# A change to a kernel

A Trainium2 kernel in raw Bass. Each change is traced through the code before it is run; then its result is given, and at the end why.

## The inputs

From the reference program:

~~~python
D_MODEL = 1024
BATCH = 1
SEQ = 1024
DEPTH = 2
HEAD_DIM = 64
RET_HEADS = 8
NSA_HEADS = 8
NSA_KV_GROUPS = 2
NSA_GROUP_SIZE = NSA_HEADS // NSA_KV_GROUPS
RET_W = RET_HEADS * HEAD_DIM
NSA_W = NSA_HEADS * HEAD_DIM
NSA_KV_W = NSA_KV_GROUPS * HEAD_DIM
N_BRANCHES = 3
EVEN_IN_W = 4 * RET_W + NSA_W + 2 * N_BRANCHES * NSA_KV_W + NSA_HEADS * N_BRANCHES
RET_CHUNK = 128
CMP_STRIDE = 16
CMP_BLOCK = 2 * CMP_STRIDE
CMP_HIDDEN = 128
SEL_BLOCK = 64
TOP_N = 8
WINDOW = 256
NSA_QBLOCK = 64
CONV_WIDTH = 3
N_GROUPS = 4
EXPERTS_PER_GROUP = 8
N_EXPERTS = N_GROUPS * EXPERTS_PER_GROUP
TOP_K_IN_GROUP = 2
D_EXPERT = 256
MOE_ROW_BLOCK = 256
N_EVEN = (DEPTH + 1) // 2
N_ODD = DEPTH // 2
RMS_EPS = 1e-6
NEG_INF = -1e30
F32 = jnp.float32
kernel_name = "hybrid_retention_nsa_shortconv_hmoe"
_drawn_inputs = setup_inputs
def setup_inputs(seed: int = 0) -> dict:
    key = jax.random.key(seed)
    k = jax.random.split(key, 24)
    nrm = lambda kk, shape, sc: jax.random.normal(kk, shape, F32) * sc
    d = HEAD_DIM
    return {
        "x": nrm(k[0], (BATCH, SEQ, D_MODEL), 1.0),
        "mix_norm_g": 1.0 + nrm(k[1], (DEPTH, D_MODEL), 0.02),
        "ffn_norm_g": 1.0 + nrm(k[2], (DEPTH, D_MODEL), 0.02),
        "ev_w_in": nrm(k[3], (N_EVEN, D_MODEL, EVEN_IN_W), D_MODEL ** -0.5),
        "ev_cmp_pe": nrm(k[4], (N_EVEN, 2, CMP_BLOCK, d), 0.1),
        "ev_w_cmp1": nrm(k[5], (N_EVEN, 2, CMP_BLOCK * d, CMP_HIDDEN), (CMP_BLOCK * d) ** -0.5),
        "ev_w_cmp2": nrm(k[6], (N_EVEN, 2, CMP_HIDDEN, d), CMP_HIDDEN ** -0.5),
        "ev_q_norm_g": 1.0 + nrm(k[7], (N_EVEN, d), 0.02),
        "ev_k_norm_g": 1.0 + nrm(k[8], (N_EVEN, N_BRANCHES, d), 0.02),
        "ev_ret_norm_g": 1.0 + nrm(k[9], (N_EVEN, d), 0.02),
        "ev_w_out": nrm(k[10], (N_EVEN, RET_W + NSA_W, D_MODEL), (RET_W + NSA_W) ** -0.5),
        "od_w_in": nrm(k[11], (N_ODD, D_MODEL, 3 * D_MODEL), D_MODEL ** -0.5),
        "od_conv_w": nrm(k[12], (N_ODD, CONV_WIDTH, D_MODEL), CONV_WIDTH ** -0.5),
        "od_conv_b": nrm(k[13], (N_ODD, D_MODEL), 0.01),
        "od_w_out": nrm(k[14], (N_ODD, D_MODEL, D_MODEL), D_MODEL ** -0.5),
        "moe_wg_group": nrm(k[15], (DEPTH, D_MODEL, N_GROUPS), D_MODEL ** -0.5),
        "moe_bg_group": nrm(k[16], (DEPTH, N_GROUPS), 0.01),
        "moe_wg_expert": nrm(k[17], (DEPTH, D_MODEL, N_EXPERTS), D_MODEL ** -0.5),
        "moe_bg_expert": nrm(k[18], (DEPTH, N_EXPERTS), 0.01),
        "moe_w_gate": nrm(k[19], (DEPTH, N_EXPERTS, D_MODEL, D_EXPERT), D_MODEL ** -0.5),
        "moe_w_up": nrm(k[20], (DEPTH, N_EXPERTS, D_MODEL, D_EXPERT), D_MODEL ** -0.5),
        "moe_w_down": nrm(k[21], (DEPTH, N_EXPERTS, D_EXPERT, D_MODEL), D_EXPERT ** -0.5),
    }
def setup_inputs(seed=0):
    import zlib
    import numpy as np
    out = dict(_drawn_inputs(seed))
    spreads = {}
    factors = {'ev_q_norm_g': 3.473, 'ev_k_norm_g': 3.525, 'od_conv_b': 3.837, 'moe_bg_group': 3.819}
    for name, (base, spread) in spreads.items():
        noise = np.random.default_rng([zlib.crc32(name.encode()), seed]).standard_normal(out[name].shape)
        drawn = base * np.exp(spread * noise) if base else spread * noise
        out[name] = __import__('jax').numpy.asarray(drawn.astype(out[name].dtype))
    for name, factor in factors.items():
        out[name] = (out[name] * factor).astype(out[name].dtype)
    return out
~~~

## The kernel

This version passes the check below. Parts that the changes do not touch are left out, as marked.

~~~python
import numpy as np
import concourse.bass as bass
from concourse import mybir
from contextlib import ExitStack
F32 = mybir.dt.float32
F32R = mybir.dt.float32r
BF16 = mybir.dt.bfloat16
I32 = mybir.dt.int32
ALU = mybir.AluOpType
ACT = mybir.ActivationFunctionType
X = mybir.AxisListType.X
ds = bass.ds
P = 128
S = 1024
D = 1024
NT = S // P
KT = D // P
HD = 64
RH = 8
NH = 8
G = 2
R = NH // G
RET_W = RH * HD
NSA_W = NH * HD
KV_W = G * HD
N_BRANCH = 3
# ... lines 27 to 32 left out
NC_ = S // CMP_STRIDE
# ... lines 34 to 42 left out
COLS = 512
class Pool_:
    ENOUGH = 80
    used_up = []
    def __init__(self, nc, name, whole=False, clear=True):
        self.nc, self.name, self.ctx, self.used, self.whole, self.clear = nc, name, ExitStack(), [], whole, clear
        if whole:
            Pool_.used_up = []
    def __enter__(self):
        return self
    def __exit__(self, *a):
        Pool_.used_up.extend(self.used)
        if (self.whole or self.clear and len(Pool_.used_up) > self.ENOUGH) and a[0] is None:
            self.nc.clear_and_free_semaphores(Pool_.used_up)
            self.nc.all_engine_barrier()
            Pool_.used_up = []
        return self.ctx.__exit__(*a)
    def sb(self, name, shape, dt=F32):
        return self.ctx.enter_context(self.nc.sbuf_tensor(f"{self.name}_{name}", shape, dt))
    def ps(self, name, shape, dt=F32):
        return self.ctx.enter_context(self.nc.psum_tensor(f"{self.name}_{name}", shape, dt))
    def sem(self, name):
        self.used.append(self.nc.alloc_semaphore(f"{self.name}_{name}"))
        return self.used[-1]
    def sems(self, name, n=2):
        return [self.sem(f"{name}{j}") for j in range(n)]
def row_of(vec, n=P):
    return bass.AP(tensor=vec.tensor, offset=vec.offset, ap=[[0, n]] + [list(x) for x in vec.ap])
# ... lines 71 to 77 stand in the diff
        ps_t = m.ps("ps_t", [P, U, KT, P])
        loaded, mixed, stored = m.sems("loaded", U), m.sems("mixed", U), m.sems("stored", U)
        summed, root_ready, normed = m.sems("summed", U), m.sems("root_ready", U), m.sems("normed", U)
        transposed, hi_ready, lo_ready = m.sems("transposed", U), m.sems("hi_ready", U), m.sems("lo_ready", U)
        gain_loaded = m.sem("gain_loaded")
        apart = m.sem("apart")
        if gain is not None:
            gains = m.sb("gains", [P, D])
            xn = m.sb("xn", [P, U, D])
# ... lines 87 to 91 left out
        if mix is not None:
            slots, gates, mix_out, region = mix
            ya = region.mix_rows(U)
            expert_rows = (ya, xn)
        rows = xn if gain is not None else xin
        with nc.Block() as block:
            @block.sync
            def _(sp):
                if gain is not None:
                    sp.dma_start(gains[:], row_of(gain)).then_inc(gain_loaded, 16)
                with sp.Fori(0, NT // U) as i:
                    for u in range(U):
                        first, second = sp.snap((U * i + u) * P), sp.snap((U * i + u) * P + S)
                        stores = sp.snap(i * 16) if mix is not None else None
                        sp.wait_ge(transposed[u], i)
                        if mix is not None:
                            sp.sem_inc(apart, 1)
                            sp.wait_ge(stored[u], stores)
                        sp.dma_start(xin[:, u, :], src[ds(first, P), :]).then_inc(loaded[u], 16)
                        if mix is not None:
                            for c, row in enumerate((first, second)):
                                sp.dma_start(expert_rows[c][:, u, :], slots[ds(row, P), :]
                                             ).then_inc(loaded[u], 16)
                    for u in range(U):
                        first = sp.snap((U * i + u) * P)
# ... lines 117 to 124 stand in the diff
            @block.scalar
            def _(act):
                if gain is not None:
                    act.wait_ge(eps_ready, 1)
                with act.Fori(0, NT // U) as i:
                    if gain is not None:
                        for u in range(U):
                            if mix is None:
                                act.wait_ge(loaded[u], 16 * i + 16)
                            else:
                                act.wait_ge(mixed[u], i + 1)
# ... lines 136 to 140 left out
                            act.activation(root[:, u:u + 1], ssq[:, u:u + 1], ACT.Sqrt, bias=eps[:],
                                           scale=1.0 / D).then_inc(root_ready[u], 1)
                    for u in range(U):
                        act.wait_ge(transposed[u], i + 1)
                        act.activation(xT_hi[:, :, ds((U * i + u) * P, P)], ps_t[:, u, :, :],
                                       ACT.Copy).then_inc(hi_ready[u], 1)
# ... lines 147 to 176 left out
            def _(pe):
                with pe.Fori(0, NT // U) as i:
                    for u in range(U):
                        pe.wait_ge(*((normed[u], i + 1) if gain is not None else (loaded[u], 16 * i + 16)))
                        pe.wait_ge(*((lo_ready[u], i) if xT_lo is not None else (hi_ready[u], i)))
# ... lines 182 to 184 left out
class Region:
    def __init__(self, m):
        self.all = m.sb("region", [P, 2 * KT * COLS])
# ... lines 188 to 191 left out
    def mixer_rows(self):
        gate, qkv, nq = NT * RET_W, 2 * 3 * RET_W, 2 * NSA_W
# ... lines 194 to 196 left out
    def mix_rows(self, n):
        return self.all[:, 0:n * D].rearrange("p (u n) -> p u n", u=n)
    def gate_up(self):
        return self.all[:, 0:2 * KT * DE].rearrange("p (j k n) -> p j k n", j=2, k=KT)
    def down(self):
        return self.all[:, 2 * KT * DE:2 * KT * DE + DE // P * D].rearrange("p (k n) -> p k n", k=DE // P)
    def rows(self):
        return self.all[:, 2 * KT * DE + DE // P * D:].rearrange("p (e n) -> p e n", e=2)
class FirstWeights:
# ... lines 206 to 216 stand in the diff
    wide = [min(COLS, width - b * COLS) for b in range(n_blocks)]
    HALF = KT // 2
    XS, BANKS = 3, 4
    with Pool_(nc, name) as m:
        raw = [region.block(b) for b in range(2)]
        xT_hi, xT_lo = m.sb("xT_hi", [P, KT, S], F32R), m.sb("xT_lo", [P, KT, S], F32R)
        w_hi = m.sb("w_hi", [P, 2, KT, COLS], F32R)
        w_lo = m.sb("w_lo", [P, 2, KT, COLS], F32R)
        xin = m.sb("xin", [P, XS, D])
        xn = m.sb("xn", [P, 2, D])
        gains = m.sb("gains", [P, D])
        stage = m.sb("stage", [P, 4, COLS])
        eps = m.sb("eps", [P, 1])
        ssq, root, rstd = (m.sb(n, [P, NT]) for n in ("ssq", "root", "rstd"))
        ps_t = m.ps("ps_t", [P, 2, KT, P])
        ps = m.ps("ps", [P, BANKS, COLS])
        gain_loaded, eps_ready = m.sem("gain_loaded"), m.sem("eps_ready")
        x_loaded, raw_loaded = m.sems("x_loaded", XS), m.sems("raw_loaded", 4)
        summed, rooted, normed, turned, x_high, x_low = (
            m.sem(n) for n in ("summed", "rooted", "normed", "turned", "x_high", "x_low"))
        hi_ready, lo_ready = m.sems("hi_ready"), m.sems("lo_ready")
        multiplied, staged = m.sem("multiplied"), m.sem("staged")
        stage_stored = m.sems("stage_stored", 4)
        w_k = w.rearrange("(k p) n -> p k n", p=P)
        with nc.Block() as block:
# ... lines 242 to 266 left out
            def _(act):
                def high(b, c):
                    at, n = slice(c * HALF, (c + 1) * HALF), wide[b]
                    act.wait_ge(raw_loaded[2 * (b % 2) + c], 16 * (b // 2 + 1))
                    if b >= 2:
                        act.wait_ge(multiplied, (b - 1) * NT)
                    act.activation(w_hi[:, b % 2, at, 0:n], raw[b % 2][:, at, 0:n], ACT.Copy).then_inc(hi_ready[b % 2], 1)
# ... lines 274 to 311 left out
            def _(dve):
                def low(b, c):
                    at, n = slice(c * HALF, (c + 1) * HALF), wide[b]
                    dve.wait_ge(hi_ready[b % 2], 2 * (b // 2) + c + 1)
                    dve.tensor_tensor(w_lo[:, b % 2, at, 0:n], raw[b % 2][:, at, 0:n],
                                      w_hi[:, b % 2, at, 0:n].bitcast(F32), ALU.subtract).then_inc(lo_ready[b % 2], 1)
# ... lines 318 to 396 left out
class ExpertData:
    def __init__(self, m, w_gate, w_up, w_down, region):
        self.first_rows = region.rows()
        self.gu, self.down, self.xg = [region.gate_up()], [region.down()], [self.first_rows[:, e, :] for e in range(2)]
        self.gu_loaded, self.down_loaded = m.sems("gu_loaded", EXPERT_BUFFERS), m.sems("down_loaded", EXPERT_BUFFERS)
        self.w_gate, self.w_up, self.w_down = w_gate, w_up, w_down
# ... lines 403 to 409 left out
    def load_gate_up(self, sp, e, buffer):
        for j, src in enumerate((self.w_gate, self.w_up)):
            sp.dma_start(self.gu[buffer][:, j, :, :],
                         src[ds(e, 1), :, :].rearrange("a (p k) n -> p (a k) n", k=KT)).then_inc(self.gu_loaded[buffer], 16)
# ... lines 414 to 417 left out
class Lists:
    def __init__(self, m, table, xn_dram):
        self.idx = m.sb("idx", [P, NE, 2], I32)
        self.loaded = m.sem("idx_loaded")
        self.gathered = m.sems("gathered", EXPERT_BUFFERS)
        self.table = table.rearrange("(s e) c -> s e c", e=NE)
        self.xn_dram = xn_dram
    def load(self, pool, w):
        pool.dma_start(self.idx[:], self.table[ds(w * P, P), :, :]).then_inc(self.loaded, 16)
        pool.wait_ge(self.loaded, w * 16 + 16)
    def gather(self, pool, e, rows, last_token):
        pool.indirect_dma_start(
# ... lines 430 to 443 stand in the diff
        xn = m.sb("xn", [P, 2, D])
        hT = m.sb("hT", [P, 2, KT, P])
        gains = m.sb("gains", [P, D])
# ... lines 447 to 463 left out
        most_f = m.sb("most_f", [P, 1])
        ps_o = m.ps("ps_o", [P, 2, D])
# ... lines 466 to 472 stand in the diff
            m.sem(n) for n in ("multiplied", "h_ready", "summed", "rooted", "normed"))
        turned, hT_ready, logits, logits_out = (m.sem(n) for n in ("turned", "hT_ready", "logits", "logits_out"))
        wr_ready = m.sem("wr_ready")
        picked, counted, counts_out, dest_ready = (m.sem(n) for n in ("picked", "counted", "counts_out", "dest_ready"))
# ... lines 477 to 489 stand in the diff
                        sp.wait_ge(normed, t - RS + 1)
                        sp.wait_ge(turned, t - RS + 1)
                    sp.dma_start(h[:, t % RS, :], residual[t * P:(t + 1) * P, :]).then_inc(res_loaded[t % RS], 16)
                for t in range(RS):
                    load_residual(t)
                sp.dma_start(gains[:], row_of(gain)).then_inc(consts_loaded, 16)
                sp.dma_start(wr[:, :, 0:NG], w_group.rearrange("(k p) n -> p k n", p=P)).then_inc(consts_loaded, 16)
                sp.dma_start(wr[:, :, NG:NL], w_expert.rearrange("(k p) n -> p k n", p=P)).then_inc(consts_loaded, 16)
                sp.dma_start(gains_T[:], gain.rearrange("(k p) -> p k", p=P), allow_slow_non_contiguous=True
                             ).then_inc(consts_loaded, 16)
                sp.dma_start(bias[:, 0:NG], row_of(b_group)).then_inc(consts_loaded, 16)
                sp.dma_start(bias[:, NG:NL], row_of(b_expert)).then_inc(consts_loaded, 16)
                sp.wait_ge(filled, 1)
                sp.dma_start(table.rearrange("(p r) c -> p (r c)", p=P), nowhere[:]).then_inc(cleared, 16)
                for t in range(NT):
                    sp.wait_ge(h_ready, 2 * t + 2)
                    sp.dma_start(stream_out[t * P:(t + 1) * P, :], h[:, t % RS, :]).then_inc(h_stored[t % RS], 16)
                    sp.wait_ge(normed, t + 1)
                    sp.dma_start(xn_dram[t * P:(t + 1) * P, :], xn[:, t % 2, :]).then_inc(xn_stored[t % 2], 16)
                    if t + RS < NT:
                        load_residual(t + RS)
                    if t == 0:
                        sp.wait_ge(w_low, 2 * CB)
                        data.load_gate_up(sp, 0, 0)
                        data.load_down(sp, 0, 0)
                for s in range(RS):
                    sp.wait_ge(h_stored[s], 16 * len(range(s, NT, RS)))
# ... lines 517 to 519 left out
            def _(pool):
# ... lines 521 to 523 left out
                pool.tensor_copy(before_b[:], cst.before[:])
                pool.tensor_copy(ones_b[:], cst.ones[:]).then_inc(bf_ready, 1)
                last_token = pool.to_reg(S - 1)
                pool.wait_ge(w_low, 2 * CB)
# ... lines 528 to 543 left out
            def _(act):
                def high(p):
                    b, c = divmod(p, 2)
                    at = slice(c * HALF, (c + 1) * HALF)
                    act.wait_ge(raw_loaded[p], 16)
                    act.activation(w_hi[:, b, at, :], raw[b][:, at, :], ACT.Copy).then_inc(w_high, 1)
                def squares(t):
# ... lines 551 to 555 left out
                    act.activation(root[:, t:t + 1], ssq[:, t:t + 1], ACT.Sqrt, bias=eps[:], scale=1.0 / D).then_inc(rooted, 1)
                def take_turned(t):
                    act.wait_ge(turned, t + 1)
# ... lines 559 to 569 stand in the diff
                act.activation(e2, den, ACT.Exp).then_inc(exps, 1)
            @block.vector
            def _(dve):
                def low(p):
                    b, c = divmod(p, 2)
                    at = slice(c * HALF, (c + 1) * HALF)
                    dve.wait_ge(w_high, p + 1)
                    dve.tensor_tensor(w_lo[:, b, at, :], raw[b][:, at, :], w_hi[:, b, at, :].bitcast(F32), ALU.subtract
                                      ).then_inc(w_low, 1)
                def add_residual(t, b):
                    at = slice(b * COLS, (b + 1) * COLS)
                    dve.wait_ge(multiplied, 2 * t + b + 1)
                    if b == 0:
                        dve.wait_ge(res_loaded[t % RS], 16 * (t // RS + 1))
                    dve.tensor_tensor(h[:, t % RS, at], ps_o[:, t % 2, at], h[:, t % RS, at], ALU.add).then_inc(h_ready, 1)
# ... lines 585 to 627 left out
                def place(t):
                    dve.wait_ge(counted, t + 1)
                    dve.scalar_tensor_tensor(pos[:, t, :], ps_c[:, 0, 0:NE], float(NE), cst.iota[:, 0:NE], ALU.mult, ALU.add
                                             ).then_inc(counts_out, 1)
                    dve.drain()
                    for c in range(2):
                        dve.tensor_tensor(v32[:, t, :], chosen[:, c, t, :], pos[:, t, :], ALU.mult)
                        dve.drain()
# ... lines 636 to 648 stand in the diff
                    if t:
                        place(t - 1)
# ... lines 651 to 653 left out
                dve.tensor_tensor(t4[:], lg[:, :, 0:NG], top.unsqueeze(2).to_broadcast([P, NT, NG]), ALU.subtract)
                dve.tensor_tensor(den, second, best, ALU.subtract).then_inc(shifted, 1)
# ... lines 656 to 658 left out
                dve.tensor_copy(most[:], most_f[:])
# ... lines 660 to 664 left out
                dve.reciprocal(gates[:, 0:NT], least)
                dve.drain()
                dve.tensor_tensor(gates[:, NT:2 * NT], e2, gates[:, 0:NT], ALU.mult)
                dve.drain()
            @block.tensor
            def _(pe):
# ... lines 671 to 688 stand in the diff
                def router(t):
                    pe.wait_ge(hT_ready, t + 1)
# ... lines 691 to 695 left out
                def count(t):
                    pe.wait_ge(picked, t + 1)
                    pe.wait_ge(counts_out, t)
                    for j in range(t + 1):
# ... lines 700 to 711 stand in the diff
                    if t:
                        router(t - 1)
# ... lines 714 to 724 left out
def experts(nc, name, data, lists, slots, most, ident):
    U, B = 8, EXPERT_BUFFERS
    STEPS = NE // U
    with Pool_(nc, name) as m:
        gu_hi, gu_lo = (m.sb(n, [P, KT, 2 * DE], F32R) for n in ("gu_hi", "gu_lo"))
        d_hi, d_lo = (m.sb(n, [P, DE // P, D], F32R) for n in ("d_hi", "d_lo"))
        x_hi, x_lo = (m.sb(n, [P, 2, KT, P], F32R) for n in ("x_hi", "x_lo"))
# ... lines 732 to 737 left out
        ps_t = m.ps("ps_t", [P, 2, 2 * P])
        ps_y = m.ps("ps_y", [P, D])
        xg, w_gu, w_d, gu_loaded, down_loaded = data.xg, data.gu, data.down, data.gu_loaded, data.down_loaded
        HALF = KT // 2
# ... lines 742 to 746 left out
        zeroed, x_turned = m.sem("zeroed"), m.sems("x_turned", B)
# ... lines 748 to 752 left out
        h_turned, h_hi_ready, h_lo_ready, y_out = (m.sem(n) for n in ("h_turned", "h_hi_ready", "h_lo_ready", "y_out"))
# ... lines 754 to 777 left out
        with nc.Block() as block:
# ... lines 779 to 890 left out
            def _(act):
                def high(n, u, piece):
                    if piece == FIRST:
                        act.wait_ge(gu_loaded[u % B], 32 * uses(n, u) + 32)
                    if piece == DOWN:
                        act.wait_ge(down_loaded[u % B], 16 * uses(n, u) + 16)
                    act.wait_ge(piece_used[piece], n * U + u)
                    hi, _, raw = pieces[piece]
                    act.activation(hi, raw(u % B), ACT.Copy).then_inc(piece_hi[piece], 1)
# ... lines 900 to 937 left out
            def _(dve):
                def low(n, u, piece):
                    dve.wait_ge(piece_hi[piece], n * U + (u + 1))
                    hi, lo, raw = pieces[piece]
                    dve.tensor_tensor(lo, raw(u % B), hi.bitcast(F32), ALU.subtract).then_inc(piece_lo[piece], 1)
# ... lines 943 to 988 left out
def gated_conv(nc, name, xT_hi, xT_lo, w, conv_w, conv_b, zT_hi, zT_lo, ahead, region):
    PARTS = (1, 2, 0)
    with Pool_(nc, name) as m:
        raw = region.conv_weights()
        w_hi = m.sb("w_hi", [P, 3, KT, P], F32R)
        w_lo = m.sb("w_lo", [P, 3, KT, P], F32R)
# ... lines 995 to 1001 left out
        raw_loaded, hi_ready, lo_ready = m.sems("raw_loaded", 3), m.sems("hi_ready", 3), m.sems("lo_ready", 3)
        product, taps_loaded = m.sems("product", 3), m.sem("taps_loaded")
        apart = m.sem("apart")
        c_out, u_ready, z_ready, z_hi, z_lo = (m.sem(n) for n in ("c_out", "u_ready", "z_ready", "z_hi", "z_lo"))
        w_k = w.rearrange("(k p) n -> p k n", p=P)
        with nc.Block() as block:
            @block.sync
            def _(sp):
# ... lines 1010 to 1014 left out
                with sp.Fori(0, KT) as i:
                    for j in range(3):
                        col = sp.snap(i * P + PARTS[j] * D)
# ... lines 1018 to 1024 stand in the diff
                    act.wait_ge(raw_loaded[j], 16 * i + 16)
                    act.wait_ge(product[j], i)
                    act.activation(w_hi[:, j, :, :], raw[:, j, :, :], ACT.Copy).then_inc(hi_ready[j], 1)
                def body(i, more):
                    for j in (1, 2):
                        high(i, j)
                    act.wait_ge(product[0], i + 1)
                    act.wait_ge(u_ready, i)
                    act.activation(c_sb[:], ps[:, 0, :], ACT.Copy).then_inc(c_out, 1)
                    if more:
                        high(i + 1, 0)
                    act.wait_ge(z_ready, i + 1)
                    act.activation(zT_hi[:, ds(i, 1), :], z_sb[:].unsqueeze(1), ACT.Copy).then_inc(z_hi, 1)
# ... lines 1038 to 1042 left out
            def _(dve):
                def low(i, j):
                    dve.wait_ge(hi_ready[j], i + 1)
                    dve.tensor_tensor(w_lo[:, j, :, :], raw[:, j, :, :], w_hi[:, j, :, :].bitcast(F32),
                                      ALU.subtract).then_inc(lo_ready[j], 1)
# ... lines 1048 to 1086 left out
def shape_constants():
    f = np.float32
    con = {}
# ... lines 1090 to 1104 left out
def retention_and_rows(nc, name, proj, ret_gain, q_gain, k_gains, cst, con, keep, y_out, region):
    PAIRS = RH // 2
# ... lines 1107 to 1110 left out
    with Pool_(nc, name) as m:
# ... lines 1112 to 1136 left out
        ps_t = m.ps("ps_t", [P, 2, PAIRS, P])
# ... lines 1138 to 1144 left out
        scored, decayed, y_taken = (m.sem(n) for n in ("scored", "decayed", "y_taken"))
# ... lines 1146 to 1148 left out
        y_done, stored = m.sem("y_done"), m.sems("stored")
# ... lines 1150 to 1394 left out
def sparse_prepare(nc, name, k_gains, pe, w1, w2, cst, keep):
    with Pool_(nc, name) as m:
        eps = m.sb("eps", [P, 1])
        with Pool_(nc, name + "C") as s:
# ... lines 1399 to 1411 left out
            ps_t = s.ps("ps_t", [HD, G, NC_])
# ... lines 1413 to 1417 left out
            with nc.Block() as block:
# ... lines 1419 to 1475 left out
                def _(dve):
# ... lines 1477 to 1504 left out
                    for a in range(2):
                        rows = slice(a * HD, (a + 1) * HD)
                        dve.tensor_copy(keep.v_cmp[rows, :, a * HD:(a + 1) * HD], ps_k[rows, :, :])
                    dve.drain()
    with Pool_(nc, name + "S") as s:
# ... lines 1510 to 1517 left out
        scored, shifted, exped, prob_ready = (s.sem(n) for n in ("scored", "shifted", "exped", "prob_ready"))
        with Pool_(nc, name + "S1") as b1:
            ps = b1.ps("ps", [P, NT, NH, NC_])
            with nc.Block() as block:
# ... lines 1522 to 1539 left out
                def _(dve):
                    n = BATCH * NH
                    def shift(b):
                        at = slice(b * BATCH, (b + 1) * BATCH)
                        m_b = mx[:, b * n:(b + 1) * n]
                        src = ps[:, at, :, :].rearrange("p t h n -> p (t h) n")
# ... lines 1546 to 1597 left out
        with Pool_(nc, name + "S2") as b2:
            pT = b2.sb("pT", [P, 2, NH // 2, P])
            ps_p = b2.ps("ps_p", [P, 2, NH // 2, P])
            ps_o = b2.ps("ps_o", [P, 2, NSA_W])
# ... lines 1602 to 1604 left out
            with nc.Block() as block:
# ... lines 1606 to 1627 left out
                def _(act):
                    act.activation(keep.gate[:], keep.gate[:], ACT.Exp, scale=-1.0).then_inc(g_exp, 1)
                    for t in range(NT):
# ... lines 1631 to 1633 left out
                        act.activation(pT[:, t % 2, :, :], ps_p[:, t % 2, :, :], ACT.Copy).then_inc(pT_ready[t % 2], 1)
                @block.vector
                def _(dve):
# ... lines 1637 to 1641 left out
                    for t in range(NT):
                        dve.wait_ge(o_done[t % 2], t // 2 + 1)
                        g_cmp = keep.gate[:, t, :].rearrange("p (h b) -> p h b", b=N_BRANCH)[:, :, 0]
                        dve.tensor_tensor(keep.o[:, t, :].rearrange("p (h d) -> p h d", d=HD),
# ... lines 1646 to 1652 stand in the diff
    ALL = HD + KEY_EXT
    CAUSAL_T = 2 * P + NT * NC_
    pairs = [(t, g) for t in range(NT) for g in range(G)]
# ... lines 1656 to 1659 left out
    EXT_ROWS, LOW = "ext", "low"
    def maxima(n):
        t = pairs[n][0]
        two = [(0, 1), (2, 3)]
        sel = two if t + 1 <= COLS // P else [(h,) for h in range(R)]
# ... lines 1665 to 1682 left out
    with Pool_(nc, name) as m:
# ... lines 1684 to 1687 left out
        prob = m.sb("prob", [P, 4, COLS])
        low = m.sb("low", [P, 2, 2, R])
# ... lines 1690 to 1692 left out
        ps_m = m.ps("ps_m", [P, 2, 2, COLS])
        ps_s = m.ps("ps_s", [P, 2, COLS])
        ps_o = m.ps("ps_o", [P, 2, COLS])
        k_high, q_high, k_low, q_low = (m.sem(n) for n in ("k_high", "q_high", "k_low", "q_low"))
# ... lines 1697 to 1703 stand in the diff
            @block.tensor
            def _(pe):
# ... lines 1706 to 1799 left out
            def _(act):
                def high(t):
                    at = slice(t * P, (t + 1) * P)
                    act.activation(KP[0:HD, :, :, at], keep.kT[:, :, :, at], ACT.Copy).then_inc(k_high, 1)
                    if t >= 2:
                        act.wait_ge(scored, n_chunks[2 * t - 2])
                    act.activation(QP[0:HD, t % 2, :, :], keep.qT[0:HD, t * NH:(t + 1) * NH, :], ACT.Copy).then_inc(q_high, 1)
# ... lines 1807 to 1839 left out
            def _(dve):
                def reduce(q):
# ... lines 1842 to 1845 left out
                    if len(hs) == 1:
                        src = ps_m[:, q % 2, :, :].rearrange("p a n -> p (a n)")[:, 0:tiles * P]
                    else:
                        src = ps_m[:, q % 2, :, 0:tiles * P]
# ... lines 1850 to 1866 left out
                def mix(n, b):
# ... lines 1868 to 1870 left out
                    gates = keep.gate[:, t, :].rearrange("p (h j) -> p h j", j=N_BRANCH)[:, heads(g), b + 1]
# ... lines 1872 to 1878 left out
                    dve.tensor_tensor(o, o, part[:], ALU.add).then_inc(mixed, 1)
# ... lines 1880 to 1882 left out
                for q, some in enumerate(jobs_of[0]):
# ... lines 1884 to 1886 left out
                for n, (t, g) in enumerate(pairs):
# ... lines 1888 to 1892 left out
                    mix(n, SELB)
                    if g == 0 and t + 1 < NT:
                        lows(t + 1)
# ... lines 1896 to 1905 stand in the diff
    tok = np.arange(S).reshape(NT, P).T
    j = np.arange(NS)
    away = (SEL * j[None, None, :] - tok[:, :, None]).astype(f)
    rows = np.concatenate([slopes[None, None, :, None] * away[:, :, None, :],
                           np.broadcast_to(slopes[None, None, :, None], (P, NT, NH, 1))], axis=3)
    con["q_rows"] = rows.reshape(P, -1)
    def key_rows(at):
        return np.concatenate([(at[None, :] // SEL == j[:, None]), (at % SEL)[None, :] * (at < S)[None, :]], axis=0)
    con["key_rows"] = key_rows(np.arange(S))
    con["cmp_rows"] = key_rows(np.arange(NC_) * CMP_STRIDE + 2 * CMP_STRIDE - 1)
    q_block = tok[:, :, None] // SEL
    forced = (j == 0) | (j == q_block) | (j == q_block - 1)
    con["forced"] = np.where(forced, 1e3, np.where(SEL * j <= tok[:, :, None], 0.0, -1e3)).reshape(P, -1)
# ... lines 1919 to 1928 left out
    con["ext"] = ext.reshape(P, -1)
# ... lines 1930 to 1934 left out
    for b in range(2):
        key_ext[EXT + b * R:EXT + (b + 1) * R, b] = 1.0
# ... lines 1937 to 1943 stand in the diff
        self.kT = m.sb("kT", [HD, 2, G, S])
        self.ext = m.sb("ext", [P, NT, NH, EXT])
        self.key_ext = m.sb("key_ext", [HD + KEY_EXT, 2, S])
        self.kcT = m.sb("kcT", [QR, G, NC_])
        self.qT = m.sb("qT", [QR, NT * NH, P])
        self.forced = m.sb("forced", [P, NT, NS])
# ... lines 1950 to 1963 stand in the diff
        slots = dram("slots", [2 * S, D])
        with Pool_(nc, "all", whole=True) as top:
            cst = Constants(top)
            gates = top.sb("gates", [P, 2 * NT])
            most = top.sb("most", [P, 1], I32)
            region = Region(top)
            with nc.Block() as block:
                constants(nc, cst, block)
            def expert_data(layer, m, region):
                return ExpertData(m, a["moe_w_gate"][layer, :, :, :], a["moe_w_up"][layer, :, :, :],
                                  a["moe_w_down"][layer, :, :, :], region)
            def moe(layer, data, lists):
# ... lines 1976 to 2004 stand in the diff
                with Pool_(nc, "oddz") as m:
                    zT_hi, zT_lo = m.sb("zT_hi", [P, KT, S], F32R), m.sb("zT_lo", [P, KT, S], F32R)
                    ahead = FirstWeights(m, a["od_w_out"][0, :, :], region)
                    with Pool_(nc, "oddx") as x:
                        xT_hi, xT_lo = x.sb("xT_hi", [P, KT, S], F32R), x.sb("xT_lo", [P, KT, S], F32R)
                        norm_transpose(nc, "mn1", stream[0], cst.ident, xT_hi, xT_lo, gain=a["mix_norm_g"][1, :],
# ... lines 2011 to 2017 stand in the diff
    with Pool_(nc, name) as m:
        rows = m.sb("rows", [P, NT, D])
        ya = m.sb("ya", [P, 2, 2, D])
        loaded, mixed, stored = m.sems("loaded", NT), m.sem("mixed"), m.sem("stored")
        with nc.Block() as block:
            @block.sync
            def _(sp):
                for t in range(NT):
                    sp.dma_start(rows[:, t, :], src[t * P:(t + 1) * P, :]).then_inc(loaded[t], 16)
                    if t >= 2:
                        sp.wait_ge(mixed, t - 1)
                    for c in range(2):
                        at = c * S + t * P
                        sp.dma_start(ya[:, t % 2, c, :], slots[at:at + P, :]).then_inc(loaded[t], 16)
            @block.vector
            def _(dve):
                for t in range(NT):
                    dve.wait_ge(loaded[t], 48)
# ... lines 2036 to 2040 left out
                    last.then_inc(mixed, 1)
# ... lines 2042 to 2047 left out
class Constants:
    def __init__(self, m):
        self.ident, self.ones, self.before = (m.sb(n, [P, P]) for n in ("ident", "ones", "before"))
        self.iota, self.iota_i = m.sb("iota", [P, 64]), m.sb("iota_i", [P, 64], I32)
# ... lines 2052 to 2054 left out
def kernel(**inputs):
# ... lines 2056 to 2063 left out
    con = {n: given(f"con_{n}", v) for n, v in sparse_constants(shape_constants()).items()}
# ... lines 2065 to 2068 left out
~~~

## The check

Each version is built for the chip and then run in the instruction-level simulator with its race detector on. The run must end, and the outputs must be finite and agree with the reference within bounds. A version can fail by a data race, a semaphore race, a deadlock, NaN or inf, wrong values, a read of memory that it has not written, or a refusal by the build. The simulator fills memory that was never written with NaN and refuses most reads of bytes that still belong to an earlier tile. The race detector takes semaphore waits and drains, with what follows from them, as order. Queue order serves between TensorE's matmuls and transposes, except in the row-tile case below; on another engine it does not order a compute instruction's write after an earlier compute instruction's read, whatever the distance. It also counts as data races, when nothing orders them, two engines on one PSUM bank and 32-partition quadrant, reads included; two matmuls from different row tiles of one tiling mode into one bank and quadrant; and two Pool instructions in which different Q7 cores both read or both write the same 16 partitions, the cores being counted from each operand's start partition. A wait on an engine's compute instruction covers its earlier compute instructions. Most reads of SBUF or PSUM bytes last written under another tensor's name are refused, padding included.

## Change 1, to the kernel above

~~~diff
--- before.py
+++ after.py
@@ -71,7 +71,7 @@
 def warm_up(pe, bank, a, b, n=18):
     for _ in range(n):
         pe.matmul(bank, a, b, start=True, stop=True)
-def norm_transpose(nc, name, src, ident, xT_hi, xT_lo=None, gain=None, mix=None, ahead=None):
+def norm_transpose(nc, name, src, ident, xT_hi, xT_lo=None, gain=None, mix=None):
     U = 4
     with Pool_(nc, name) as m:
         xin = m.sb("xin", [P, U, D])
@@ -117,8 +117,6 @@
                         if mix is not None:
                             sp.wait_ge(mixed[u], i + 1)
                             sp.dma_start(mix_out[ds(first, P), :], xin[:, u, :]).then_inc(stored[u], 16)
-                if ahead is not None:
-                    ahead.load(sp)
                 if mix is not None:
                     for u in range(U):
                         sp.wait_ge(stored[u], 16 * (NT // U))
@@ -206,11 +204,11 @@
     def __init__(self, m, w, region):
         self.w_k = w.rearrange("(k p) n -> p k n", p=P)
         self.raw = [region.block(b) for b in range(2)]
-        self.loaded = m.sems("first_loaded")
-    def load(self, sp):
+        self.loaded = m.sems("first_loaded", 4)
+    def load(self, sp, b):
         for c in range(2):
             at = slice(c * (KT // 2), (c + 1) * (KT // 2))
-            sp.dma_start(self.raw[0][:, at, :], self.w_k[:, at, 0:COLS]).then_inc(self.loaded[c], 16)
+            sp.dma_start(self.raw[b][:, at, :], self.w_k[:, at, b * COLS:(b + 1) * COLS]).then_inc(self.loaded[2 * b + c], 16)
 def norm_project(nc, name, src, gain, w, width, out, cst, region):
     full = width // COLS
     n_blocks = -(-width // COLS)
@@ -430,14 +428,20 @@
             out=rows, out_offset=None, in_=self.xn_dram,
             in_offset=bass.IndirectOffsetOnAxis(ap=self.idx[:, e, 0:1], axis=0),
             bounds_check=last_token, oob_is_err=False).then_inc(self.gathered[e % EXPERT_BUFFERS], 16)
-def project_and_route(nc, name, xT_hi, xT_lo, w, ahead, residual, stream_out, gain, w_group, b_group, w_expert, b_expert,
-                      xn_dram, table, gates, most, cst, data, lists):
+def project_and_route(nc, name, xT_hi, xT_lo, ahead, residual, stream_out, gain, w_group, b_group, w_expert, b_expert,
+                      xn_dram, table, gates, most, cst, data, lists, rows=None):
     NL = NG + NE
     HALF = KT // 2
     CB = D // COLS
     RS = 3
     with Pool_(nc, name) as m:
         raw = ahead.raw
+        if rows is not None:
+            attended, mixer = rows
+            retained = m.sb("retained", [P, NT, RET_W])
+            x_hi, x_lo = m.sb("x_hi", [P, 2, KT, P], F32R), m.sb("x_lo", [P, 2, KT, P], F32R)
+            retained_loaded = m.sems("retained_loaded", NT)
+            x_turned, x_high, x_low = m.sem("x_turned"), m.sem("x_high"), m.sem("x_low")
         w_hi = m.sb("w_hi", [P, CB, KT, COLS], F32R)
         w_lo = m.sb("w_lo", [P, CB, KT, COLS], F32R)
         h = m.sb("h", [P, RS, D])
@@ -466,7 +470,7 @@
         ps_t = m.ps("ps_t", [P, KT, P])
         ps_l = m.ps("ps_l", [P, 2, COLS // 2])
         ps_c = m.ps("ps_c", [P, 2, COLS // 2])
-        raw_loaded = ahead.loaded + m.sems("raw_loaded")
+        raw_loaded = ahead.loaded
         w_high, w_low, consts_loaded = m.sem("w_high"), m.sem("w_low"), m.sem("consts_loaded")
         res_loaded, h_stored, xn_stored = m.sems("res_loaded", RS), m.sems("h_stored", RS), m.sems("xn_stored", 2)
         multiplied, h_ready, summed, rooted, normed = (
@@ -477,13 +481,14 @@
         eps_ready, bf_ready, filled, cleared, coded, listed = (
             m.sem(n) for n in ("eps_ready", "bf_ready", "filled", "cleared", "coded", "listed"))
         shifted, exps = m.sem("shifted"), m.sem("exps")
-        w_k = w.rearrange("(k p) n -> p k n", p=P)
         with nc.Block() as block:
             @block.sync
             def _(sp):
-                for c in range(2):
-                    at = slice(c * HALF, (c + 1) * HALF)
-                    sp.dma_start(raw[1][:, at, :], w_k[:, at, COLS:2 * COLS]).then_inc(raw_loaded[2 + c], 16)
+                if rows is not None:
+                    for t in range(NT):
+                        sp.dma_start(retained[:, t, :], mixer[t * P:(t + 1) * P, :]).then_inc(retained_loaded[t], 16)
+                else:
+                    ahead.load(sp, 1)
                 def load_residual(t):
                     if t >= RS:
                         sp.wait_ge(h_stored[t % RS], 16 * (t // RS))
@@ -559,11 +564,26 @@
                     if t >= 2:
                         act.wait_ge(logits, t - 1)
                     act.activation(hT[:, t % 2, :, :], ps_t[:], ACT.Copy).then_inc(hT_ready, 1)
-                for p in range(2 * CB):
-                    high(p)
+                def take_rows(t):
+                    act.wait_ge(x_turned, t + 1)
+                    if t >= 2:
+                        act.wait_ge(multiplied, 2 * (t - 2) + 2)
+                    act.activation(x_hi[:, t % 2, :, :], ps_t[:], ACT.Copy).then_inc(x_high, 1)
+                if rows is not None:
+                    high(0)
+                    take_rows(0)
+                    high(1)
+                    high(2)
+                    high(3)
+                    take_rows(1)
+                else:
+                    for p in range(2 * CB):
+                        high(p)
                 act.wait_ge(eps_ready, 1)
                 for t in range(NT):
                     take_turned(t)
+                    if rows is not None and t + 2 < NT:
+                        take_rows(t + 2)
                     squares(t)
                 act.wait_ge(shifted, 1)
                 act.activation(e4[:], t4[:], ACT.Exp).then_inc(exps, 1)
@@ -636,13 +656,22 @@
                         dve.tensor_reduce(dest_f[:, c, t:t + 1], v32[:, t, :], X, ALU.add)
                         dve.drain()
                     dve.tensor_copy(dest[:, :, t], dest_f[:, :, t]).then_inc(dest_ready, 1)
+                def rest_of_rows(t):
+                    dve.wait_ge(x_high, t + 1)
+                    dve.tensor_tensor(x_lo[:, t % 2, :, :], ps_t[:], x_hi[:, t % 2, :, :].bitcast(F32), ALU.subtract
+                                      ).then_inc(x_low, 1)
                 dve.memset(eps[:], EPS).then_inc(eps_ready, 1)
-                for p in range(2 * CB):
+                low(0)
+                if rows is not None:
+                    rest_of_rows(0)
+                for p in range(1, 2 * CB):
                     low(p)
                 dve.wait_ge(consts_loaded, 16 * 6)
                 dve.tensor_tensor(wr[:], wr[:], gains_T[:].unsqueeze(2).to_broadcast([P, KT, NL]), ALU.mult).then_inc(wr_ready, 1)
                 for t in range(NT):
                     add_residual(t, 0)
+                    if rows is not None and t + 1 < NT:
+                        rest_of_rows(t + 1)
                     if t:
                         choose(t - 1)
                     add_residual(t, 1)
@@ -671,18 +700,33 @@
                 def multiply(t, b, half):
                     if half == 0 and t >= 2:
                         pe.wait_ge(h_ready, 2 * (t - 2) + b + 1)
-                    at, cols = slice(t * P, (t + 1) * P), slice(b * COLS, (b + 1) * COLS)
+                    cols = slice(b * COLS, (b + 1) * COLS)
                     if t == 0:
                         pe.wait_ge(w_low, 2 * b + half + 1)
+                    if rows is not None:
+                        hi, lo = x_hi[:, t % 2, :, :], x_lo[:, t % 2, :, :]
+                        pe.wait_ge(x_low, t + 1)
+                    else:
+                        hi, lo = xT_hi[:, :, t * P:(t + 1) * P], xT_lo[:, :, t * P:(t + 1) * P]
                     for k in range(half * HALF, (half + 1) * HALF):
-                        for j, (a, w_part) in enumerate(((xT_hi, w_hi), (xT_hi, w_lo), (xT_lo, w_hi))):
-                            last = pe.matmul(ps_o[:, t % 2, cols], a[:, k, at], w_part[:, b, k, :],
+                        for j, (a, w_part) in enumerate(((hi, w_hi), (hi, w_lo), (lo, w_hi))):
+                            last = pe.matmul(ps_o[:, t % 2, cols], a[:, k, :], w_part[:, b, k, :],
                                              start=(k == 0 and j == 0), stop=(k == KT - 1 and j == 2))
                     if half == 1:
                         last.then_inc(multiplied, 1)
+                def turn_rows(t):
+                    pe.wait_ge(retained_loaded[t], 16)
+                    pe.wait_ge(hT_ready, max(0, t - 1))
+                    pe.wait_ge(x_low, t)
+                    for k in range(KT):
+                        here = retained[:, t, k * P:(k + 1) * P] if k < RET_W // P else attended[:, t, k * P - RET_W:(k + 1) * P - RET_W]
+                        last = pe.transpose(ps_t[:, k, :], here, cst.ident[:])
+                    last.then_inc(x_turned, 1)
                 def turn(t):
                     pe.wait_ge(h_ready, 2 * t + 2)
                     pe.wait_ge(hT_ready, t)
+                    if rows is not None:
+                        pe.wait_ge(x_low, min(NT, t + 2))
                     for k in range(KT):
                         last = pe.transpose(ps_t[:, k, :], h[:, t % RS, k * P:(k + 1) * P], cst.ident[:])
                     last.then_inc(turned, 1)
@@ -700,12 +744,18 @@
                         last = pe.matmul(ps_c[:, 0, 0:NE], before_b[:] if j == 0 else ones_b[:], both[:, t - j, :],
                                          start=(j == 0), stop=(j == t))
                     last.then_inc(counted, 1)
-                warm_up(pe, ps_o[:, 1, 0:COLS], xT_hi[:, 0, 0:P], xT_hi[:, 0, 0:COLS], 12)
+                if rows is not None:
+                    warm_up(pe, ps_o[:, 1, 0:P], cst.ident[:], cst.ident[:], 24)
+                    turn_rows(0)
+                else:
+                    warm_up(pe, ps_o[:, 1, 0:COLS], xT_hi[:, 0, 0:P], xT_hi[:, 0, 0:COLS], 12)
                 for t in range(NT):
                     multiply(t, 0, 0)
                     if t:
                         turn(t - 1)
                     multiply(t, 0, 1)
+                    if rows is not None and t + 1 < NT:
+                        turn_rows(t + 1)
                     if t == 1:
                         pe.wait_ge(wr_ready, 1)
                         pe.wait_ge(bf_ready, 1)
@@ -1018,7 +1068,7 @@
                         sp.wait_ge(lo_ready[j], i)
                         sp.sem_inc(apart, 1)
                         sp.dma_start(raw[:, j, :, :], w_k[:, :, ds(col, P)]).then_inc(raw_loaded[j], 16)
-                ahead.load(sp)
+                ahead.load(sp, 0)
             @block.scalar
             def _(act):
                 def high(i, j):
@@ -1646,7 +1696,7 @@
                                           ps_o[:, t % 2, :].rearrange("p (h d) -> p h d", d=HD),
                                           g_cmp.unsqueeze(2).to_broadcast([P, NH, HD]), ALU.mult).then_inc(o_taken[t % 2], 1)
                     dve.drain()
-def sparse_attend(nc, name, cst, keep, y_out):
+def sparse_attend(nc, name, cst, keep, ahead):
     FAR = WINDOW // P
     SELB, WINB = 0, 1
     TOP = HD + EXT
@@ -1697,7 +1747,7 @@
         keys_copied, queries_copied = m.sem("keys_copied"), m.sem("queries_copied")
         ext_turned, ext_ready = m.sem("ext_turned"), m.sem("ext_ready")
         compared, reduced, low_turned, low_ready = (m.sem(n) for n in ("compared", "reduced", "low_turned", "low_ready"))
-        scored, exped, weighted, mixed, stored = (m.sem(n) for n in ("scored", "exped", "weighted", "mixed", "stored"))
+        scored, exped, weighted, mixed = (m.sem(n) for n in ("scored", "exped", "weighted", "mixed"))
         def heads(g):
             return slice(g * R, (g + 1) * R)
         with nc.Block() as block:
@@ -1896,10 +1946,8 @@
                     mix(n, WINB)
             @block.sync
             def _(sp):
-                for t in range(NT):
-                    sp.wait_ge(mixed, 2 * G * (t + 1))
-                    sp.dma_start(y_out[t * P:(t + 1) * P, RET_W:RET_W + NSA_W], keep.o[:, t, :]).then_inc(stored, 16)
-                sp.wait_ge(stored, 16 * NT)
+                for b in range(2):
+                    ahead.load(sp, b)
 def sparse_constants(con):
     f = np.float32
     slopes = f(2) ** (f(-8) * np.arange(1, NH + 1, dtype=f) / f(NH))
@@ -1937,7 +1985,7 @@
     con["key_ext"] = key_ext.reshape(KEY_EXT, -1)
     return {k: np.ascontiguousarray(v, dtype=f) for k, v in con.items()}
 class Kept:
-    def __init__(self, m):
+    def __init__(self, m, o):
         self.v_all = m.sb("v", [P, NT * 2 * G * (HD + 1) + P])
         self.v = self.v_all[:, 0:NT * 2 * G * (HD + 1)].rearrange("p (t b g d) -> p t b g d", b=2, g=G, d=HD + 1)
         self.gate = m.sb("gate", [P, NT, NH * N_BRANCH])
@@ -1950,14 +1998,14 @@
         self.masks = m.sb("masks", [P, 4 * P + NT * NC_], BF16)
         self.ident_b = m.sb("ident_b", [P, P], BF16)
         self.v_cmp = m.sb("v_cmp", [P, G, 2 * HD])
-        self.o = m.sb("o", [P, NT, NSA_W])
+        self.o = o
 def trunk(nc, a, con, out):
     ctx = ExitStack()
     with ctx:
         def dram(name, shape, dt=F32):
             return nc.dram_tensor(name, shape, dt).ap()
         proj = dram("proj", [S, IN_W])
-        mixer = dram("mixer", [S, D])
+        mixer = dram("mixer", [S, RET_W])
         stream = [dram(f"stream{j}", [S, D]) for j in range(3)]
         xn = dram("xn", [S, D])
         table = dram("table", [NE * CAP, 2], I32)
@@ -1976,29 +2024,28 @@
                 with Pool_(nc, f"experts{layer}") as m:
                     data.take_rest(m)
                     experts(nc, f"ex{layer}", data, lists, slots, most, cst.ident)
-            def route(layer, name, xT_hi, xT_lo, w, ahead, residual, data, lists):
-                project_and_route(nc, name, xT_hi, xT_lo, w, ahead, residual, stream[2 * layer], a["ffn_norm_g"][layer, :],
+            def route(layer, name, xT_hi, xT_lo, ahead, residual, data, lists, rows=None):
+                project_and_route(nc, name, xT_hi, xT_lo, ahead, residual, stream[2 * layer], a["ffn_norm_g"][layer, :],
                                   a["moe_wg_group"][layer, :, :], a["moe_bg_group"][layer, :],
                                   a["moe_wg_expert"][layer, :, :], a["moe_bg_expert"][layer, :], xn, table, gates, most, cst,
-                                  data, lists)
+                                  data, lists, rows)
             with Pool_(nc, "in") as m:
                 norm_project(nc, "in0", a["x"][0, :, :], a["mix_norm_g"][0, :], a["ev_w_in"][0, :, :], IN_W, proj, cst, region)
-            with Pool_(nc, "mix0") as m:
-                keep = Kept(m)
-                with Pool_(nc, "raw") as raw:
-                    keep.kvc2 = raw.sb("kvc2", [P, 2, NT, G, 2, HD])
-                    retention_and_rows(nc, "ret", proj, a["ev_ret_norm_g"][0, :], a["ev_q_norm_g"][0, :],
-                                       a["ev_k_norm_g"][0, :, :], cst, con, keep, mixer, region)
-                    sparse_prepare(nc, "prep", a["ev_k_norm_g"][0, :, :], a["ev_cmp_pe"][0, :, :, :],
-                                   a["ev_w_cmp1"][0, :, :, :], a["ev_w_cmp2"][0, :, :, :], cst, keep)
-                sparse_attend(nc, "att", cst, keep, mixer)
             with Pool_(nc, "even") as held:
                 lists, data = Lists(held, table, xn), expert_data(0, held, region)
-                with Pool_(nc, "out") as m:
-                    xT_hi, xT_lo = m.sb("xT_hi", [P, KT, S], F32R), m.sb("xT_lo", [P, KT, S], F32R)
-                    ahead = FirstWeights(m, a["ev_w_out"][0, :, :], region)
-                    norm_transpose(nc, "tr0", mixer, cst.ident, xT_hi, xT_lo, ahead=ahead)
-                    route(0, "out0", xT_hi, xT_lo, a["ev_w_out"][0, :, :], ahead, a["x"][0, :, :], data, lists)
+                ahead = FirstWeights(held, a["ev_w_out"][0, :, :], region)
+                with Pool_(nc, "mixed") as r:
+                    attended = r.sb("attended", [P, NT, NSA_W])
+                    with Pool_(nc, "mix0") as m:
+                        keep = Kept(m, attended)
+                        with Pool_(nc, "raw") as raw:
+                            keep.kvc2 = raw.sb("kvc2", [P, 2, NT, G, 2, HD])
+                            retention_and_rows(nc, "ret", proj, a["ev_ret_norm_g"][0, :], a["ev_q_norm_g"][0, :],
+                                               a["ev_k_norm_g"][0, :, :], cst, con, keep, mixer, region)
+                            sparse_prepare(nc, "prep", a["ev_k_norm_g"][0, :, :], a["ev_cmp_pe"][0, :, :, :],
+                                           a["ev_w_cmp1"][0, :, :, :], a["ev_w_cmp2"][0, :, :, :], cst, keep)
+                        sparse_attend(nc, "att", cst, keep, ahead)
+                    route(0, "out0", None, None, ahead, a["x"][0, :, :], data, lists, rows=(attended, mixer))
                 moe(0, data, lists)
             with Pool_(nc, "odd") as held:
                 lists, data = Lists(held, table, xn), expert_data(1, held, region)
@@ -2011,7 +2058,7 @@
                                        mix=(slots, gates, stream[1], region))
                         gated_conv(nc, "conv", xT_hi, xT_lo, a["od_w_in"][0, :, :], a["od_conv_w"][0, :, :],
                                    a["od_conv_b"][0, :], zT_hi, zT_lo, ahead, region)
-                    route(1, "out1", zT_hi, zT_lo, a["od_w_out"][0, :, :], ahead, stream[1], data, lists)
+                    route(1, "out1", zT_hi, zT_lo, ahead, stream[1], data, lists)
                 moe(1, data, lists)
             finish(nc, "end", stream[2], slots, gates, out)
 def finish(nc, name, src, slots, gates, out):
~~~

### Trace

1. Hunks in order.
 - `norm_transpose` loses `ahead`.
 - `FirstWeights` gets four semaphores and `load(sp, b)`.
 - `project_and_route` drops `w` and gains `rows`, `retained`, `x_hi`, `x_lo`, `retained_loaded` (8) and `x_turned`, `x_high`, `x_low`. `raw_loaded` becomes `ahead.loaded`. Sync loads either `retained` or block 1.
 - ACT gains `take_rows`, DVE gains `rest_of_rows`, and PE gains `turn_rows` plus new operands in `multiply`. Both paths share `ps_t`.
 - `gated_conv` calls `load(sp, 0)`. `sparse_attend` drops its stores and loads both blocks.
 - `Kept.o` becomes `attended`, `mixer` shrinks to [S, RET_W], and the pools are re-nested.

2. Weight loads. Index `2 * b + c` gives 0,1 for block 0 and 2,3 for block 1. `high(p)` waits `raw_loaded[p]` for 16 and reads `raw[b]` with `b, c = divmod(p, 2)`. The indices match and each semaphore gets one DMA. In the odd layer block 0 comes from `gated_conv` and block 1 from `ahead.load(sp, 1)`, so again each is incremented once. The semaphores sit in `held` (even) or `oddz`, so no inner pool exit clears them while the DMA is in flight.

3. Does something still use `region` when `sparse_attend` overwrites all 32 KiB of it? `sparse_prepare` and `sparse_attend` take no region. `retention_and_rows` uses it, and at least three blocks of `sparse_prepare` lie between. The printed `Kept` fields are separate `m.sb` tensors. The later overwrite by `load_gate_up` waits `w_low` at 4. `low(p)` waits `w_high` p+1, so ACT and DVE have both finished with `raw`. Closed.

4. Space and banks in `project_and_route`. Removed: `xT_hi` and `xT_lo`, 64 KiB. Added: `attended` 16, `retained` 16, `x_hi` 8 and `x_lo` 8, so 48 KiB. No PSUM tensor is added: `ps_o` 4 banks, `ps_t` 2, `ps_l` 1, `ps_c` 1, eight in all. During the mixer only `idx` is new, 32*2*4 = 256 bytes, since `attended` equals the old `o`. Seventeen extra semaphores live there, under the 256 on the core, of which some are reserved.

5. First trips. PE: warm-up writes `ps_o[:, 1, 0:P]` from the F32 identity, then `turn_rows(0)` waits `retained_loaded[0]`, which sync issues first, and two zero waits. It reads `retained[:, 0]` for k = 0..3 and `attended[:, 0, 0:512]` for k = 4..7. `x_turned` = 1. ACT: `high(0)`, `take_rows(0)`, `x_high` = 1. DVE: `low(0)`, `rest_of_rows(0)`, `x_low` = 1. `multiply(0,0,0)` needs `w_low` 1 and `x_low` 1. The second half needs `w_low` 2, from `high(1)` and `low(1)`. Then `turn_rows(1)` needs `x_low` 1, so both readers of `ps_t` are done. `take_rows(1)` on ACT follows `high(3)`, so `low(2)` and `low(3)` do not depend on it.

6. Middle trips: can ACT, placed in `take_rows(t + 2)` before `squares(t)`, hold up DVE and then PE? For t=2, `take_rows(4)` needs `x_turned` 5 and `multiplied` 6. `turn_rows(4)` is in PE trip 3, after `multiply(3,0,*)` and `turn(2)`. Those need `x_low` 4 (`rest_of_rows(3)`, DVE trip 2, before `choose(1)`), `h_ready` 6, and `hT_ready` 3 from `take_turned(2)`, which ACT has just run. `take_turned(2)` needs `logits` 1, already made by `router(0)`. None of these needs `squares(2)`. Then `rest_of_rows(4)` in DVE trip 3 gets `x_high` 5. No cycle appears on the printed lines; the bodies of `choose` and the normalising step are left out.

7. Sharing of `ps_t`. `turn(t)` runs after `turn_rows(t + 1)`, so it must see `x_low` t+2, and it waits `min(NT, t + 2)`. At t=7 the wait is 8, the final count. `turn_rows(t)` overwrites what `turn(t - 2)` wrote and waits `hT_ready` t-1, the matching count: 7 maps to 6. ACT and DVE never read the banks together, because DVE waits `x_high` and the next ACT read follows a PE write gated on `x_low`. Closed by those waits.

8. Slots of `x_hi` and `x_lo`. `take_rows(2)` waits `multiplied` 2, both column blocks of t=0. PE had waited `x_low` 1 before them, so DVE's read of the old `x_hi` is covered too. `rest_of_rows(2)` waits `x_high` 3, which follows that wait, so the old `x_lo` is free. At t=7 the count is 12, made by t=5. Closed.

9. Removed waits in `sparse_attend`: `sp.wait_ge(mixed, 2 * G * (t + 1))` covered the last `dve.tensor_tensor(o, o, part[:], ALU.add)`, and the block ends with `mix(n, WINB)`. Could PE read `attended` before it lands? Row 7 is read in `turn_rows(7)` after `x_low` 7, increments of later DVE instructions, and a wait on those covers the earlier add. Row 0's mixes lie many pairs back, before later reuse of the attention's PSUM slots. What remains is the attention's memory reused by a DMA such as `retained`. That hangs on the end of the block. The all-engine barrier is described as drain plus wait on every engine, which orders the add. That `Block` ends in such a barrier is not printed, and several blocks end in explicit `dve.drain()`, so some doubt stays.

10. Names and DRAM. `attended` is written through `keep.o` and read under the same tensor, whose pool outlives `mix0`. `mixer` is [1024, 512], with reads of full rows of 512. The store in `retention_and_rows` is left out; `RET_W` columns are what it had to fill before, since `sparse_attend` filled the rest. Products use hi*hi, hi*lo and lo*hi as before, so the values should be the same.

11. Weighing. The riskiest new access is `turn_rows` and `turn` alternating in `ps_t`, closed by `pe.wait_ge(x_low, min(NT, t + 2))` and `pe.wait_ge(hT_ready, max(0, t - 1))`. The leftover risk is the unwaited last `mixed` add at the block end, a possible data race. The forecast is that the version passes.

Verdict before the run: it passes the check (chance of passing: 80 in 100).

### Result

The version passed the check. It also gave the right result on a Trainium2 chip.

## Why change 1 passed

A near version deadlocked:

~~~text
DeadlockException: Deadlock detected!
simulate(): machine quiescent with 6 timeline(s) still parked — deadlock:
  Core 0: SP waits for DVE, DVE waits for ACT, ACT waits for PE, PE waits for SP.
  The program has branches, so an instruction said to be still to come may never run.
  Core 0: SP is stuck at I-6019 (DMACopy, kernel.py:517): out0_normed (Sem153) is 0 and must be >= 1. DVE I-6286 (TensorScalarPtr, kernel.py:615) would add 1, but comes 2 instructions after I-6284, where DVE is stuck; 7 more instructions would add to it.
[cut]
~~~

From that version to this one:

~~~diff
--- before.py
+++ after.py
@@ -439,7 +439,7 @@
         if rows is not None:
             attended, mixer = rows
-            retained = m.sb("retained", [P, 2, RET_W])
+            retained = m.sb("retained", [P, NT, RET_W])
             x_hi, x_lo = m.sb("x_hi", [P, 2, KT, P], F32R), m.sb("x_lo", [P, 2, KT, P], F32R)
-            retained_loaded = m.sems("retained_loaded")
+            retained_loaded = m.sems("retained_loaded", NT)
             x_turned, x_high, x_low = m.sem("x_turned"), m.sem("x_high"), m.sem("x_low")
         w_hi = m.sb("w_hi", [P, CB, KT, COLS], F32R)
@@ -485,11 +485,7 @@
             @block.sync
             def _(sp):
-                def load_retained(t):
-                    if t >= 2:
-                        sp.wait_ge(x_turned, t - 1)
-                    sp.dma_start(retained[:, t % 2, :], mixer[t * P:(t + 1) * P, :]).then_inc(retained_loaded[t % 2], 16)
                 if rows is not None:
-                    load_retained(0)
-                    load_retained(1)
+                    for t in range(NT):
+                        sp.dma_start(retained[:, t, :], mixer[t * P:(t + 1) * P, :]).then_inc(retained_loaded[t], 16)
                 else:
                     ahead.load(sp, 1)
@@ -518,6 +514,4 @@
                     if t + RS < NT:
                         load_residual(t + RS)
-                    if rows is not None and t + 2 < NT:
-                        load_retained(t + 2)
                     if t == 0:
                         sp.wait_ge(w_low, 2 * CB)
@@ -722,9 +716,9 @@
                         last.then_inc(multiplied, 1)
                 def turn_rows(t):
-                    pe.wait_ge(retained_loaded[t % 2], 16 * (t // 2 + 1))
+                    pe.wait_ge(retained_loaded[t], 16)
                     pe.wait_ge(hT_ready, max(0, t - 1))
                     pe.wait_ge(x_low, t)
                     for k in range(KT):
-                        here = retained[:, t % 2, k * P:(k + 1) * P] if k < RET_W // P else attended[:, t, k * P - RET_W:(k + 1) * P - RET_W]
+                        here = retained[:, t, k * P:(k + 1) * P] if k < RET_W // P else attended[:, t, k * P - RET_W:(k + 1) * P - RET_W]
                         last = pe.transpose(ps_t[:, k, :], here, cst.ident[:])
                     last.then_inc(x_turned, 1)
~~~

The weak point is the new ACT order: `take_rows(t + 2)` stands before `squares(t)`. In trip 0, `take_rows(2)` waits for `x_turned` 3, which only `turn_rows(2)` on PE supplies. PE first needs retention row tile 2 in SBUF.

Here SP issues all eight `retained` loads before any wait, each into its own slot and semaphore (`retained_loaded[t]`, 16). The `retained` tile that `turn_rows(2)` reads therefore depends on nothing that SP does later.

The near version had two slots and called `load_retained(2)` in SP's trip 0, after `sp.wait_ge(normed, t + 1)`. `normed` 1 needs `squares(0)`, which stands behind `take_rows(2)` on ACT. The circle is SP on `normed`, DVE on ACT (likely `rooted`), ACT on PE (likely `x_turned` 3), PE on SP (likely `retained_loaded[0]` at 32). The message prints the four links and names `out0_normed` as 0 where 1 is needed; the other three semaphores are inferred from the code.

The deciding rule comes from the code, with the message agreeing: each queue runs its waits in program order, so a load queued behind a wait cannot feed that wait.

Sharing of `ps_t` holds by `pe.wait_ge(x_low, min(NT, t + 2))` and `pe.wait_ge(hT_ready, max(0, t - 1))`.

The trace in hindsight. The forecast was right. Step 6 came nearest: it asked whether `take_rows(t + 2)` before `squares(t)` could close a circle, but followed only ACT, DVE and PE. SP's upfront `retained` loads, the link that breaks the circle, are only listed in step 1 and used in step 5 for tile 0. Steps 7 and 8 close the PSUM and slot reuse with counts that recount correctly.

One attribution in step 6 is false: it counts `hT_ready` 3 among the needs of `multiply(3,0,*)` and `turn(2)`, but `turn(2)` waits for `hT_ready` 2, and it is `turn_rows(4)` that waits for 3. The conclusion of that step stands. 

Step 6 left the bodies of `choose` and the normalising step open, step 9 the end of the `Block`, step 10 the store in `retention_and_rows`. The passing run settles these doubts for the simulator, and the chip gave the right result. The possible race of step 9 was not reported.

To carry over. When a change puts a wait for a later tile ahead of the current tile's work on one engine, follow that tile back to its DMA and check that the issuing queue does not first wait for the work now held up.
